# A change to a kernel

A Trainium2 kernel in Tile. Each change is traced through the code before it is run; then its result is given, and at the end why.

## The inputs

From the reference program:

~~~python
D_MODEL = 1024
BATCH = 1
SEQ = 512
DEPTH = 2
CTX_LEN = 256
GRID_W = 64
N_EVEN = (DEPTH + 1) // 2
N_ODD = DEPTH // 2
EPS = 1e-6
RET_HEADS = 4
RET_HEAD_DIM = D_MODEL // 8
RET_W = RET_HEADS * RET_HEAD_DIM
RET_CHUNK = 128
ROPE_BASE = 10000.0
ROPE_PAIRS = (RET_HEAD_DIM // 8, 3 * RET_HEAD_DIM // 16, 3 * RET_HEAD_DIM // 16)
CONV_CH = D_MODEL // 2
CONV_K = 31
EVEN_IN = 4 * RET_W + 2 * CONV_CH
EVEN_MIX = RET_W + CONV_CH
POOL_CH = D_MODEL // 2
POOL_WINDOWS = (2, 4, 8, 16)
POOL_GROUPS = len(POOL_WINDOWS)
POOL_GC = POOL_CH // POOL_GROUPS
SG_CH = D_MODEL // 2
SG_GROUPS = 4
SG_GC = SG_CH // SG_GROUPS
SG_CHUNK = 128
ODD_IN = POOL_CH + 2 * SG_CH
ODD_MIX = POOL_CH + SG_CH
D_FF = ((8 * D_MODEL // 3 + 255) // 256) * 256
kernel_name = 'hybrid_retention_conformer_pool_gmlp_prefix_dit'
_first_inputs = setup_inputs
_narrow_inputs = setup_inputs
~~~

The reference program's inputs, by name, type and shape:

~~~text
x: float32 [1, 512, 1024]
c: float32 [1, 1024]
ctx: float32 [1, 256, 1024]
c_ctx: float32 [1024]
ada_w: float32 [2, 1024, 6144]
ada_b: float32 [2, 6144]
norm_w: float32 [2, 2, 1024]
even_w_in: float32 [1, 1024, 3072]
even_w_out: float32 [1, 1024, 1024]
ret_decay_logit: float32 [1, 2, 4]
conv_dw_w: float32 [1, 31, 512]
conv_ln_w: float32 [1, 512]
conv_ln_b: float32 [1, 512]
odd_w_in: float32 [1, 1024, 1536]
odd_w_out: float32 [1, 1024, 1024]
pool_w: float32 [1, 4, 128, 128]
pool_scale: float32 [1, 512]
sg_ln_w: float32 [1, 512]
sg_ln_b: float32 [1, 512]
sg_w: float32 [1, 4, 128, 128]
sg_b: float32 [1, 4, 128]
ffn_w_gate: float32 [2, 1024, 2816]
ffn_w_up: float32 [2, 1024, 2816]
ffn_w_down: float32 [2, 2816, 1024]
final_norm_w: float32 [1024]
~~~

## The kernel

This version passes the check below. Parts that the changes do not touch are left out, as marked.

~~~python
from contextlib import ExitStack
import numpy as np
import concourse.bass as bass
import concourse.tile as tile
from concourse import mybir
from concourse._compat import with_exitstack
F32 = mybir.dt.float32
F32R = mybir.dt.float32r
BF16 = mybir.dt.bfloat16
AF = mybir.ActivationFunctionType
ALU = mybir.AluOpType
AX = mybir.AxisListType
P = 128
D = 1024
KD = 8
T = 512
C = 256
DEPTH = 2
NH = 4
CONV_K = 31
DFF = 2816
EPS = 1e-6
WINDOWS = (2, 4, 8, 16)
GRID_W = 64
HALVES = (slice(0, 256), slice(256, 512))
PAIRS = (16, 24, 24)
URGENT = 3000
AHEAD = 1500
EVEN_RATE = 0.2
ADA_RATE = 0.25
# ... lines 31 to 38 stand in the diff
V_NORM = 96
V_FIN = 128
V_CLW = 136
V_CLB = 140
V_PSC = 144
V_CW = 148
V_N = 272
K_ID = 0
K_EDGE = 128
K_LW = 154
K_N = 160
def edge_cols():
    cols = []
    for w in WINDOWS:
# ... lines 53 to 55 left out
        lo = np.clip(t - left, 0, T - 1)
        hi = np.clip(t + right, 0, T - 1)
# ... lines 58 to 60 left out
def shape_constants():
# ... lines 62 to 71 left out
    for lt in range(2):
# ... lines 73 to 84 left out
    ac = angles(np.arange(C), z, z)
    a = ax.T
    rope = [np.concatenate([np.cos(a), np.cos(a)], 0), np.concatenate([-np.sin(a), np.sin(a)], 0)]
    for f in (np.concatenate([np.cos(ac), np.cos(ac)], 1), np.concatenate([-np.sin(ac), np.sin(ac)], 1)):
        rope += [f[:P], f[P:]]
    rope.append(np.broadcast_to(np.arange(T), (P, T)))
    rope = np.ascontiguousarray(np.concatenate(rope, 1).astype(np.float32))
    return k, lin, rope
@with_exitstack
def trunk_kernel(ctx: ExitStack, tc: tile.TileContext, A, out: bass.AP):
    nc = tc.nc
    const = ctx.enter_context(tc.tile_pool(name="const", bufs=1))
# ... lines 97 to 103 stand in the diff
    def nm(s):
        cnt[0] += 1
        return f"{s}{cnt[0]}"
    def slot(dt=F32, cols=T):
        return act.tile([P, cols], dt, name=nm("a"), tag="act")
    def bank(kind="g"):
        pool = psum.get(kind, psum["g"])
        return pool.tile([P, 512], F32, name=nm("p" + kind), tag="p")
    def psum_pool(name, bufs):
        return tc.tile_pool(name=name, bufs=bufs, space=bass.MemoryType.PSUM)
    def sm(cols, tag, dt=F32):
        return small.tile([P, cols], dt, name=nm("s"), tag=tag)
    latest = [None]
    def noted(op):
        def f(**kw):
            latest[0] = op(**kw).ins
        return f
    TT = noted(nc.vector.tensor_tensor)
    TS = noted(nc.vector.tensor_scalar)
    STT = noted(nc.vector.scalar_tensor_tensor)
    ACT = nc.scalar.activation
# ... lines 125 to 133 stand in the diff
    ones = const.tile([P, P], F32, name="ones")
# ... lines 135 to 146 stand in the diff
    def place(piece):
        at = latest[0]
        if pace["place"]:
            with tc.issue_after(at):
                piece()
        else:
            piece()
        latest[0] = at
    def tick(us):
        if filler:
            pace["due"] += us * pace["rate"]
            while filler and pace["due"] >= filler[0][0]:
                cost, piece = filler.pop(0)
# ... lines 160 to 163 left out
    def drain(keep=0):
        while len(filler) > keep:
            place(filler.pop(0)[1])
    def split_w(raw, cols):
        hi = whl.tile([P, 1024], F32R, name=nm("wh"), tag="wh")
        lo = whl.tile([P, 1024], F32R, name=nm("wl"), tag="wl")
        ACT(out=hi[:, :cols], in_=raw, func=AF.Copy)
        nc.vector.tensor_tensor(out=lo[:, :cols], in0=raw, in1=hi[:, :cols].bitcast(F32), op=ALU.subtract)
        return hi, lo
    def load_w(w, k0, kn, c0, cn):
        per = 1024 // cn
        res = []
        with tc.high_priority(offset=AHEAD):
            for a in range(0, kn, per):
                n = min(kn - a, per)
                raw = wraw.tile([P, 1024], F32, name=nm("raw"), tag="raw")
                r0 = (k0 + a) * P
                nc.sync.dma_start(out=raw[:, :n * cn].rearrange("p (k c) -> p k c", c=cn),
                                  in_=w[r0:r0 + n * P, c0:c0 + cn].rearrange("(k p) c -> p k c", p=P))
                hi, lo = split_w(raw[:, :n * cn], n * cn)
# ... lines 184 to 189 stand in the diff
        with tc.high_priority(offset=AHEAD):
            for a, tag in ((0, "wh"), (2, "wl")):
                raw = whl.tile([P, 1024], F32, name=nm("wf"), tag=tag)
                r0 = (k0 + a) * P
                nc.sync.dma_start(out=raw.rearrange("p (k c) -> p k c", c=512),
                                  in_=w[r0:r0 + 2 * P, c0:c0 + 512].rearrange("(k p) c -> p k c", p=P))
                res += [raw[:, :512], raw[:, 512:]]
        return res
    def mm1(ps, L, R, first, last):
        nc.tensor.matmul(ps, L, R, start=first, stop=last)
        tick(4 * R.shape[1] / 2400)
    def out_proj(w, k0, rhs, gate, parts):
        W = [load_raw(w, k0, c0) for c0 in (0, 512)]
        for c in parts:
            for d in range(KD):
                s = slice((d % 4) * P, (d % 4 + 1) * P)
                ps = bank()[:, :c.stop - c.start]
                for k in range(4):
                    mm1(ps, W[d // 4][k][:, s], rhs[k][:, c], k == 0, k == 3)
                STT(out=xT[d][:, c], in0=ps, scalar=gate[:, d:d + 1], in1=xT[d][:, c], op0=ALU.mult, op1=ALU.add)
    def split(src, cols=T, hi_eng="act"):
        hi = slot(F32R)
        lo = slot(F32R)
        if hi_eng == "act":
            ACT(out=hi[:, :cols], in_=src, func=AF.Copy)
        else:
            nc.vector.tensor_copy(out=hi[:, :cols], in_=src)
        TT(out=lo[:, :cols], in0=src, in1=hi[:, :cols].bitcast(F32), op=ALU.subtract)
        return hi[:, :cols], lo[:, :cols]
    def mm3(ps, L, R, first, last):
        (lh, ll), (rh, rl) = L, R
        nc.tensor.matmul(ps, lh, rl, start=first, stop=False)
        nc.tensor.matmul(ps, lh, rh, start=False, stop=False)
        nc.tensor.matmul(ps, ll, rh, start=False, stop=last)
        tick(3 * rh.shape[1] / 2400)
    def gemm(w, kn, c0, ntile, rhs, evac, k0=0):
        cn = ntile * P
        per = 1024 // cn
        ps = [bank() for _ in range(ntile)]
# ... lines 229 to 239 left out
        W = load_w(w, 0, KD, c0, 512)
# ... lines 241 to 251 left out
    def gemm_last(w, k0, rhs, gate):
        W = [load_w(w, k0, 4, c0, 512) for c0 in (0, 512)]
        for c in HALVES:
            for d in range(KD):
                s = slice((d % 4) * P, (d % 4 + 1) * P)
                ps = bank()
                for k in range(4):
                    hi, lo = W[d // 4][k]
                    mm3(ps[:, :256], (hi[:, s], lo[:, s]), (rhs[k][0][:, c], rhs[k][1][:, c]), k == 0, k == 3)
                STT(out=xT[d][:, c], in0=ps[:, :256], scalar=gate[:, d:d + 1], in1=xT[d][:, c],
                    op0=ALU.mult, op1=ALU.add)
    def gemm_acc(w, k0, kn, rhs, gate):
        for half in range(2):
            def ev(i, ps):
# ... lines 266 to 301 stand in the diff
        res = []
        for k in range(KD):
            t = tiles[k] if in_place else slot()
            TT(out=t[:, :n], in0=tiles[k], in1=pb, op=ALU.mult)
            res.append(t[:, :n])
        return res
    def modulated(t, acol, scol, dst=None):
        n = t.shape[1]
        ACT(out=t, in_=t, func=AF.Identity, scale=acol, bias=scol)
        if dst is None and n == T:
            return split(t, n)
        if dst is None:
            both = slot(F32R)
            dst = both[:, :n], both[:, n:2 * n]
        ACT(out=dst[0], in_=t, func=AF.Copy)
        TT(out=dst[1], in0=t, in1=dst[0].bitcast(F32), op=ALU.subtract)
        return dst
# ... lines 319 to 329 left out
        o = V_NORM + (2 * l + i) * 8
        STT(out=a, in0=scale, scalar=1.0, in1=vec[:, o:o + 8], op0=ALU.add, op1=ALU.mult)
        return a
    mods = {}
    araw = [None]
    def row_dot(raw, row, dst, last=True):
        STT(out=raw if last else dump, in0=raw, scalar=1.0, in1=row, op0=ALU.mult, op1=ALU.mult, accum_out=dst)
    def ada(l, m):
        acc = const.tile([P, KD], F32, name=nm("acc"))
        md = const.tile([P, KD], F32, name=nm("mod"))
# ... lines 340 to 346 stand in the diff
                if d == KD - 1:
                    o = V_ADAB + 48 * l + 8 * m
                    TT(out=md, in0=acc, in1=vec[:, o:o + 8], op=ALU.add)
            return f
        return [(1.2, piece(d)) for d in range(KD)]
    def even_start(pool):
        w_in = A["even_w_in"]
# ... lines 354 to 360 stand in the diff
            return raws
        crow = []
        for i in range(2):
# ... lines 364 to 415 stand in the diff
            ACT(out=t, in_=ps[4 + i], func=AF.Sigmoid)
# ... lines 417 to 439 stand in the diff
        for i in range(4):
            u = dpool.tile([P, PW], F32, name=f"u{i}")
            nc.vector.memset(u[:, :W2], 0.0)
# ... lines 443 to 448 stand in the diff
                    cv[i] = slot()
                wcol = cwc[:, i * CONV_K + j:i * CONV_K + j + 1]
                src = up[i][:, j:j + T]
                if j == 0:
                    ACT(out=cv[i], in_=src, func=AF.Copy, scale=wcol)
# ... lines 454 to 493 stand in the diff
            nc.sync.dma_start(out=rope_x[i], in_=A["rope"][:, i * T:(i + 1) * T])
        nc.sync.dma_start(out=rope_c, in_=A["rope"][:, 2 * T:2 * T + 2 * C])
        trow = slot()
        nc.sync.dma_start(out=trow, in_=A["rope"][:, 2 * T + 2 * C:])
        lin = dpool.tile([P, 896], F32, name="lin")
        nc.sync.dma_start(out=lin, in_=A["lin"])
        def rope(ps, n, cosT, sinT):
            a = slot()
            b = slot()
            ACT(out=b[0:64, :n], in_=ps[64:128, :n], func=AF.Copy)
            ACT(out=b[64:128, :n], in_=ps[0:64, :n], func=AF.Copy)
            TT(out=a[:, :n], in0=ps[:, :n], in1=cosT, op=ALU.mult)
# ... lines 506 to 511 stand in the diff
            s = slice(i * P, (i + 1) * P)
            ps = bank()
# ... lines 514 to 519 stand in the diff
            ps = bank()
            for k in range(KD):
                mm3(ps, (hc[k][0][:, s], hc[k][1][:, s]), W[k], k == 0, k == KD - 1)
            a = slot()
            b = slot()
            pv, av, bv = (t.rearrange("p (h f e) -> p h f e", h=NH, f=2) for t in (ps, a, b))
            for f in range(2):
                ACT(out=bv[:, :, f, :], in_=pv[:, :, 1 - f, :], func=AF.Copy)
            for t, src, o in ((a, ps, 0), (b, b, 2 * P)):
                tab = rope_c[:, o + j * P:o + (j + 1) * P].unsqueeze(1).broadcast_to([P, NH, P])
                TT(out=t.rearrange("p (h e) -> p h e", h=NH), in0=src.rearrange("p (h e) -> p h e", h=NH),
# ... lines 531 to 546 stand in the diff
            ps = bank()
            for k in range(KD):
                mm3(ps, (hc[k][0][:, s], hc[k][1][:, s]), W[k], k == 0, k == KD - 1)
            vd = [slot() for _ in range(2)]
            for d in range(2):
                for h in range(NH):
                    hs = slice(h * P, (h + 1) * P)
                    ACT(out=vd[d][:, hs], in_=ps[:, hs], func=AF.Copy, scale=lw[:, j, d, h:h + 1])
            vc.append(vd)
        scl = float(P) ** -0.5
        S = []
        for g in range(2):
            ps = bank()
            for h in range(2 * g, 2 * g + 2):
                hs = slice(h * P, (h + 1) * P)
                for d in range(2):
                    o = (h % 2) * 256 + d * P
                    for j in range(2):
                        nc.tensor.matmul(ps[:, o:o + P], kc[j][:, hs], vc[j][d][:, hs], start=(j == 0), stop=(j == 1))
# ... lines 566 to 581 stand in the diff
            TS(out=t2[:, mid], in0=lin[:, mid], scalar1=1.0, scalar2=nlg[:, 4 + h:5 + h], op0=ALU.add, op1=ALU.mult)
            STT(out=t2[:, mid], in0=lin[:, mid], scalar=lg[:, h:h + 1], in1=t2[:, mid], op0=ALU.mult, op1=ALU.min)
            ACT(out=t2[:, mid], in_=t2[:, mid], func=AF.Exp)
# ... lines 585 to 590 stand in the diff
                nc.tensor.matmul(pmn, ones, cv[i], start=(i == 0), stop=(i == 3))
            xc = []
            for i in range(4):
                t = slot()
                STT(out=t, in0=pmn, scalar=-1.0 / 512, in1=cv[i], op0=ALU.mult, op1=ALU.add)
                xc.append(t)
            pb = rstd_bcast(sumsq(xc), 1.0 / 512)
            conv_cat = []
            for i in range(4):
                TT(out=xc[i], in0=xc[i], in1=pb, op=ALU.mult)
                t = slot()
                ACT(out=t, in_=xc[i], func=AF.Silu, scale=vec[:, V_CLW + i:V_CLW + i + 1],
# ... lines 603 to 649 stand in the diff
        w_in = A["odd_w_in"]
        a = scale_vec(mods[(1, 1)], 1, 0)
        hx, second = norm_mod_x(a, mods[(1, 0)])
        bcr = [slot() for _ in range(3)]
        for i in range(3):
            nc.scalar.dma_start(out=bcr[i], in_=A["rows"][i:i + 1, :].partition_broadcast(P))
        sgw = slot()
        nc.scalar.dma_start(out=sgw, in_=A["sg_wT"])
        plw = slot()
        nc.scalar.dma_start(out=plw.rearrange("p (g d) -> p g d", g=4),
                            in_=A["pool_w"].rearrange("g c d -> c g d"))
# ... lines 661 to 766 left out
    with tc.tile_pool(name="start", bufs=1) as pool, psum_pool("psS", 8) as psum["g"]:
        even = even_start(pool)
    with psum_pool("psEg", 4) as psum["g"], psum_pool("psEm", 4) as psum["m"]:
        with tc.tile_pool(name="even", bufs=1) as pool:
# ... lines 771 to 773 left out
    with tc.tile_pool(name="ada", bufs=1) as pool:
        araw[0] = pool
# ... lines 776 to 781 left out
        drain()
    with tc.tile_pool(name="odd", bufs=1) as pool:
# ... lines 784 to 786 left out
        with tc.high_priority(offset=URGENT):
# ... lines 788 to 801 left out
    def cols(v):
        return v.reshape(-1, P).T
    vec = np.concatenate([
        cols(f["ada_b"]), cols(f["norm_w"]), cols(f["final_norm_w"]), cols(f["conv_ln_w"][0]),
        cols(f["conv_ln_b"][0]), cols(f["pool_scale"][0]),
        f["conv_dw_w"][0].T.reshape(4, P, CONV_K).transpose(1, 0, 2).reshape(P, 4 * CONV_K),
    ], 1)
    kst, lin, rope = shape_constants()
# ... lines 810 to 829 left out
    A = {n: nc.dram_tensor(f"in_{n}", a.shape, F32, kind="ExternalInput").ap() for n, a in arrays.items()}
# ... lines 831 to 835 left out
~~~

## The check

Each version is built for the chip and then run in the instruction-level simulator with its race detector on. The run must end, and the outputs must be finite and agree with the reference within bounds. A version can fail by a data race, a semaphore race, a deadlock, NaN or inf, wrong values, a read of memory that it has not written, or a refusal by the build. The simulator fills memory that was never written with NaN and refuses most reads of bytes that still belong to an earlier tile. Tile gives a tile its slot at its first write; tiles of one tag take their slots in the order in which the code first writes them, while other ready work may be reordered; a deadlock over slots is found when the kernel is built.

## Change 1, to the kernel above

~~~diff
--- before.py
+++ after.py
@@ -31,8 +31,19 @@
 PLACE_EVEN = False
 PLACE_FFN = True
 START_BUFS = 6
-LAG = 3
-OWN = 3
+ACT_SLOTS = 46
+WARM0 = 1
+WARM1 = 0
+WARM2 = 0
+HOLD = 3
+AR_BUFS = 2
+R_ENG = 'act'
+PE_TILES = 1
+PE_EVERY = 1
+TAKES = (1, 1, 0, 0, 2)
+DEEP = 3
+KEEP = 36
+ADA_AT = 3
 BANKS_G = 6
 PIECES = (8, 6, 4, 4)
 V_ADAB = 0
@@ -97,7 +108,7 @@
     xres = ctx.enter_context(tc.tile_pool(name="xres", bufs=1))
     wraw = ctx.enter_context(tc.tile_pool(name="wraw", bufs=4))
     whl = ctx.enter_context(tc.tile_pool(name="whl", bufs=5))
-    act = ctx.enter_context(tc.tile_pool(name="act", bufs=45))
+    act = ctx.enter_context(tc.tile_pool(name="act", bufs=ACT_SLOTS))
     small = ctx.enter_context(tc.tile_pool(name="small", bufs=4))
     psum = {}
     cnt = [0]
@@ -125,9 +136,7 @@
     GTS = nc.gpsimd.tensor_scalar
     GTT = nc.gpsimd.tensor_tensor
     vec = const.tile([P, V_N], F32, name="vec")
-    nc.scalar.dma_start(out=vec, in_=A["vec"])
     kst = const.tile([P, K_N], F32, name="kst")
-    nc.scalar.dma_start(out=kst, in_=A["kst"])
     lgz = const.tile([P, 8], F32, name="lgz")
     nc.scalar.dma_start(out=lgz, in_=A["ret_decay_logit"].partition_broadcast(P))
     ident = kst[:, K_ID:K_ID + P]
@@ -135,12 +144,17 @@
     nc.vector.memset(ones, 1.0)
     mhalf = const.tile([P, 4], F32, name="mhalf")
     nc.vector.memset(mhalf, -0.5)
+    eps = const.tile([P, 1], F32, name="eps")
+    nc.vector.memset(eps, EPS)
+    first = const.tile([P, 4], F32, name="first")
+    ACT(out=first, in_=mhalf, func=AF.Silu)
     dump = const.tile([P, D], BF16, name="dump")
     xT = []
     for k in range(KD):
         x = xres.tile([P, T], F32, name=f"x{k}")
         nc.sync.dma_start(out=x, in_=A["xT"][k * P:(k + 1) * P, :])
         xT.append(x)
+    nc.sync.dma_start(out=kst, in_=A["kst"])
     cbx = const.tile([P, D], F32, name="cbx")
     filler = []
     pace = {"rate": 0.0, "due": 0.0, "place": PLACE_EVEN}
@@ -184,6 +198,16 @@
                 for k in range(n):
                     s = slice(k * cn, (k + 1) * cn)
                     res.append((hi[:, s], lo[:, s]))
+        return res
+    def load_slots(w, k0, c0):
+        res = []
+        with tc.high_priority(offset=AHEAD):
+            for a in range(0, KD, 2):
+                raw = wraw.tile([P, 1024], F32, name=nm("raw"), tag="raw")
+                r0 = (k0 + a) * P
+                nc.sync.dma_start(out=raw.rearrange("p (k c) -> p k c", c=512),
+                                  in_=w[r0:r0 + 2 * P, c0:c0 + 512].rearrange("(k p) c -> p k c", p=P))
+                res += [split(raw[:, :512]), split(raw[:, 512:])]
         return res
     def load_raw(w, k0, c0):
         res = []
@@ -266,36 +290,44 @@
                 d = half * 4 + i
                 STT(out=xT[d], in0=ps, scalar=gate[:, d:d + 1], in1=xT[d], op0=ALU.mult, op1=ALU.add)
             gemm(w, kn, half * 512, 4, rhs, ev, k0=k0)
-    def rstd_bcast(ss, mean_scale, diag=None):
+    def rstd_diag(ss, mean_scale, eng="dve"):
         n = ss.shape[1]
         nt = n // P
         p4 = bank("m")
         for j in range(nt):
             nc.tensor.matmul(p4[:, j:j + 1], ss[:, j * P:(j + 1) * P], ones[:, 0:1], start=True, stop=True)
-        v = sm(4, "v")
-        TS(out=v[:, :nt], in0=p4[:, :nt], scalar1=mean_scale, scalar2=EPS, op0=ALU.mult, op1=ALU.add)
+        v = sm(4, "v")[:, :nt]
+        if eng == "act":
+            ACT(out=v, in_=p4[:, :nt], func=AF.Identity, scale=mean_scale, bias=eps)
+        else:
+            TS(out=v, in0=p4[:, :nt], scalar1=mean_scale, scalar2=EPS, op0=ALU.mult, op1=ALU.add)
         r = sm(4, "r")
-        nc.gpsimd.tensor_tensor(out=r[:, :nt], in0=v[:, :nt], in1=mhalf[:, :nt], op=ALU.pow)
+        nc.gpsimd.tensor_tensor(out=r[:, :nt], in0=v, in1=mhalf[:, :nt], op=ALU.pow)
         dg = slot()
         for j in range(nt):
             dj = dg[:, j * P:(j + 1) * P]
-            if diag != "act":
+            if eng == "act":
+                ACT(out=dj, in_=ident, func=AF.Copy, scale=r[:, j:j + 1])
+            else:
                 TS(out=dj, in0=ident, scalar1=r[:, j:j + 1], scalar2=None, op0=ALU.mult)
-            else:
-                ACT(out=dj, in_=ident, func=AF.Copy, scale=r[:, j:j + 1])
-        pb = bank("m")
-        nc.tensor.matmul(pb[:, :n], ones, dg[:, :n], start=True, stop=True)
-        return pb[:, :n]
+        return dg[:, :n]
+    def spread(dg, kind="m"):
+        pb = bank(kind)[:, :dg.shape[1]]
+        nc.tensor.matmul(pb, ones, dg, start=True, stop=True)
+        return pb
+    def rstd_bcast(ss, mean_scale, eng="dve"):
+        return spread(rstd_diag(ss, mean_scale, eng))
     def sumsq(tiles):
         n = tiles[0].shape[1]
-        ss = None
+        sums = []
         for t in tiles:
-            q = slot()
-            ACT(out=q[:, :n], in_=t, func=AF.Square)
-            if ss is not None:
-                TT(out=q[:, :n], in0=ss[:, :n], in1=q[:, :n], op=ALU.add)
-            ss = q
-        return ss[:, :n]
+            q = slot()[:, :n]
+            ACT(out=q, in_=t, func=AF.Square)
+            if len(sums) == 2:
+                TT(out=q, in0=sums.pop(0), in1=q, op=ALU.add)
+            sums.append(q)
+        TT(out=sums[1], in0=sums[0], in1=sums[1], op=ALU.add)
+        return sums[1]
     def normed(tiles, in_place=False):
         n = tiles[0].shape[1]
         pb = rstd_bcast(sumsq(tiles), 1.0 / D)
@@ -340,7 +372,7 @@
         mods[(l, m)] = md
         def piece(d):
             def f():
-                raw = araw[0].tile([P, D], F32, name=nm("ar"), tag="ar", bufs=2)
+                raw = araw[0].tile([P, D], F32, name=nm("ar"), tag="ar", bufs=AR_BUFS)
                 r0 = m * D + d * P
                 nc.sync.dma_start(out=raw, in_=A["ada_wT"][l, r0:r0 + P, :])
                 row_dot(raw, cbx, acc[:, d:d + 1])
@@ -354,7 +386,10 @@
         def load_ada(k):
             raws = []
             for m in range(2):
-                raw = pool.tile([P, D], F32, name=nm("ar"), tag="ar", bufs=START_BUFS)
+                if k < HOLD:
+                    raw = pool.tile([P, D], F32, name=nm("ar"), tag="ar", bufs=START_BUFS)
+                else:
+                    raw = whl.tile([P, D], F32, name=nm("ar"), tag=("wh", "wl")[m])
                 r0 = m * D + k * P
                 nc.sync.dma_start(out=raw, in_=A["ada_wT"][0, r0:r0 + P, :])
                 raws.append(raw)
@@ -364,52 +399,121 @@
             cr = pool.tile([P, D], F32, name=nm("ar"), tag="ar", bufs=START_BUFS)
             nc.gpsimd.dma_start(out=cr[0:1, :], in_=A["c2"][i:i + 1, :])
             crow.append(cr)
-        raws = [load_ada(0)]
-        ssx = sumsq(xT)
+        raws = []
+        wrs = []
+        def load_wr(k):
+            wr = wraw.tile([P, D], F32, name=nm("raw"), tag="raw")
+            nc.sync.dma_start(out=wr, in_=w_in[k * P:(k + 1) * P, 2048:3072])
+            wrs.append(wr)
+        cacc = const.tile([P, 2, KD], F32, name="cacc")
+        acol = const.tile([P, KD], F32, name="acol")
+        xacc = const.tile([P, 2, KD], F32, name="xacc")
+        adab = vec[:, V_ADAB:V_ADAB + 16].rearrange("p (m d) -> p m d", m=2)
         cbc = pool.tile([P, D], F32, name="cbc")
-        for i, cb in enumerate((cbx, cbc)):
+        hx = []
+        last_act = None
+        def warm(n, rhs):
+            ps = bank()
+            for _ in range(n):
+                nc.tensor.matmul(ps[:, :256], ones, rhs[:, :256], start=True, stop=True)
+        def c_rows(i, cb):
             for j in range(2):
                 s = slice(j * T, (j + 1) * T)
                 ps = bank()
                 nc.tensor.matmul(ps, ones[0:1, :], crow[i][0:1, s], start=True, stop=True)
-                ACT(out=cb[:, s], in_=ps, func=AF.Silu)
-        pb = rstd_bcast(ssx, 1.0 / D, "dve")
-        cacc = const.tile([P, 2, KD], F32, name="cacc")
-        acol = const.tile([P, KD], F32, name="acol")
-        xacc = const.tile([P, 2, KD], F32, name="xacc")
-        adab = vec[:, V_ADAB:V_ADAB + 16].rearrange("p (m d) -> p m d", m=2)
+                yield lambda s=s, ps=ps: ACT(out=cb[:, s], in_=ps, func=AF.Silu)
+        def dots(k, m):
+            row_dot(raws[k][m], cbx, xacc[:, m, k:k + 1], last=False)
+        def cols(k):
+            TT(out=xacc[:, :, k:k + 1], in0=xacc[:, :, k:k + 1], in1=adab[:, :, k:k + 1], op=ALU.add)
+            STT(out=acol[:, k:k + 1], in0=xacc[:, 1, k:k + 1], scalar=1.0, in1=vec[:, V_NORM + k:V_NORM + k + 1],
+                op0=ALU.add, op1=ALU.mult)
+        def hi_of(src):
+            hi = slot(F32R)
+            nonlocal last_act
+            last_act = ACT(out=hi, in_=src, func=AF.Copy).ins
+            return hi
+        def lo_of(src, hi):
+            lo = slot(F32R)
+            TT(out=lo, in0=src, in1=hi.bitcast(F32), op=ALU.subtract)
+            return lo
         def ctx_dots(k):
             for m in range(2):
                 row_dot(raws[k][m], cbc, cacc[:, m, k:k + 1])
-        hx = []
-        ps = [bank() for _ in range(8)]
-        for k in range(KD):
-            wr = wraw.tile([P, D], F32, name=nm("raw"), tag="raw")
-            nc.sync.dma_start(out=wr, in_=w_in[k * P:(k + 1) * P, 2048:3072])
-            if k:
-                raws.append(load_ada(k))
-            for m in range(2):
-                row_dot(raws[k][m], cbx, xacc[:, m, k:k + 1], last=False)
-            TT(out=xacc[:, :, k:k + 1], in0=xacc[:, :, k:k + 1], in1=adab[:, :, k:k + 1], op=ALU.add)
-            STT(out=acol[:, k:k + 1], in0=xacc[:, 1, k:k + 1], scalar=1.0, in1=vec[:, V_NORM + k:V_NORM + k + 1],
-                op0=ALU.add, op1=ALU.mult)
-            t = slot()
-            TT(out=t, in0=xT[k], in1=pb, op=ALU.mult)
-            hx.append(modulated(t, acol[:, k:k + 1], xacc[:, 0, k:k + 1]))
-            if k < OWN:
-                hi, lo = split_w(wr, D)
-                W = [(hi[:, :T], lo[:, :T]), (hi[:, T:], lo[:, T:])]
-            else:
-                W = [split(wr[:, :T]), split(wr[:, T:])]
-            for i in (4, 5, 6, 7, 0, 1, 2, 3):
-                hi, lo = W[i // 4]
-                s = slice((i % 4) * P, (i % 4 + 1) * P)
-                mm3(ps[i], (hi[:, s], lo[:, s]), hx[k], k == 0, k == KD - 1)
-            if k >= LAG:
-                ctx_dots(k - LAG)
-        for k in range(KD - LAG, KD):
-            ctx_dots(k)
-        TT(out=cacc, in0=cacc, in1=adab, op=ALU.add)
+        raws.append(load_ada(0))
+        nc.sync.dma_start(out=vec, in_=A["vec"])
+        load_wr(0)
+        with tc.manual_schedule(engines={mybir.EngineType.DVE, mybir.EngineType.Activation, mybir.EngineType.PE}):
+            sums = []
+            for k in range(KD):
+                q = slot()
+                ACT(out=q, in_=xT[k], func=AF.Square)
+                warm(WARM0, xT[k])
+                if len(sums) == 2:
+                    TT(out=q, in0=sums.pop(0), in1=q, op=ALU.add)
+                sums.append(q)
+                if k == 4:
+                    rows = list(c_rows(0, cbx))
+            for f in rows:
+                f()
+            TT(out=sums[1], in0=sums[0], in1=sums[1], op=ALU.add)
+            p4 = bank()
+            for j in range(4):
+                nc.tensor.matmul(p4[:, j:j + 1], sums[1][:, j * P:(j + 1) * P], ones[:, 0:1], start=True, stop=True)
+            dots(0, 0)
+            v = sm(4, "v")
+            TS(out=v, in0=p4[:, :4], scalar1=1.0 / D, scalar2=EPS, op0=ALU.mult, op1=ALU.add)
+            r = sm(4, "r")
+            nc.gpsimd.tensor_tensor(out=r, in0=v, in1=mhalf, op=ALU.pow)
+            rows = list(c_rows(1, cbc))
+            warm(WARM1, xT[0])
+            dots(0, 1)
+            dg = slot()
+            for j in range(4):
+                dj = dg[:, j * P:(j + 1) * P]
+                if j % 2:
+                    ACT(out=dj, in_=ident, func=AF.Copy, scale=r[:, j:j + 1])
+                else:
+                    TS(out=dj, in0=ident, scalar1=r[:, j:j + 1], scalar2=None, op0=ALU.mult)
+            pb = bank()
+            nc.tensor.matmul(pb, ones, dg, start=True, stop=True)
+            warm(WARM2, xT[0])
+            cols(0)
+            rb = slot()
+            ps = [bank() for _ in range(8)]
+            for k in range(KD):
+                wh = [hi_of(wrs[k][:, :T]), hi_of(wrs[k][:, T:])]
+                if k:
+                    dots(k, 1)
+                    cols(k)
+                else:
+                    W = [(wh[0], lo_of(wrs[k][:, :T], wh[0]))]
+                t = slot()
+                TT(out=t, in0=xT[k], in1=rb if k else pb, op=ALU.mult)
+                ACT(out=t, in_=t, func=AF.Identity, scale=acol[:, k:k + 1], bias=xacc[:, 0, k:k + 1])
+                th = hi_of(t)
+                if k:
+                    W = [(wh[0], lo_of(wrs[k][:, :T], wh[0]))]
+                else:
+                    ACT(out=rb, in_=pb, func=AF.Copy)
+                W.append((wh[1], lo_of(wrs[k][:, T:], wh[1])))
+                if k < KD - 1:
+                    raws.append(load_ada(k + 1))
+                    load_wr(k + 1)
+                    if k:
+                        dots(k + 1, 0)
+                hx.append((th, lo_of(t, th)))
+                if k == 0:
+                    dots(1, 0)
+                for i in (4, 5, 6, 7, 0, 1, 2, 3):
+                    hi, lo = W[i // 4]
+                    s = slice((i % 4) * P, (i % 4 + 1) * P)
+                    mm3(ps[i], (hi[:, s], lo[:, s]), hx[k], k == 0, k == KD - 1)
+                if k == 0:
+                    for f in rows:
+                        f()
+            held = latest[0]
+            held_act = last_act
         us = []
         for i in range(4):
             t = slot()
@@ -417,23 +521,19 @@
             us.append(t)
         for i in range(4):
             TT(out=us[i], in0=ps[i], in1=us[i], op=ALU.mult)
-        return hx, us, cacc
-    def even_layer(dpool, hx, us, cacc):
+        def ctx_cols():
+            with tc.issue_after(held):
+                for k in range(KD):
+                    ctx_dots(k)
+            TT(out=cacc, in0=cacc, in1=adab, op=ALU.add)
+            return cacc
+        return hx, us, ctx_cols, held, held_act
+    def even_layer(dpool, hx, us, ctx_cols, held, held_act):
         araw[0] = dpool
         w_in = A["even_w_in"]
         w_out = A["even_w_out"]
         W2 = CONV_K // 2
         PW = T + 2 * W2
-        cT = []
-        for k in range(0, KD, 2):
-            c = slot()
-            nc.sync.dma_start(out=c.rearrange("p (k t) -> p k t", k=2),
-                              in_=A["ctxT"][k * P:(k + 2) * P, :].rearrange("(k p) t -> p k t", p=P))
-            cT += [c[:, :C], c[:, C:]]
-        ac = const.tile([P, KD], F32, name="ac")
-        STT(out=ac, in0=cacc[:, 1, :], scalar=1.0, in1=vec[:, V_NORM:V_NORM + 8], op0=ALU.add, op1=ALU.mult)
-        tcx = normed(cT, True)
-        hc = [modulated(tcx[k], ac[:, k:k + 1], cacc[:, 0, k:k + 1]) for k in range(KD)]
         cwc = vec[:, V_CW:V_CW + 4 * CONV_K]
         cv = [None] * 4
         up = []
@@ -443,6 +543,33 @@
             nc.vector.memset(u[:, W2 + T:], 0.0)
             ACT(out=u[:, W2:W2 + T], in_=us[i], func=AF.Copy)
             up.append(u)
+        cwh = const.tile([P, CONV_K], F32R, name="cwh")
+        ACT(out=cwh, in_=cwc[:, :CONV_K], func=AF.Copy)
+        cwl = const.tile([P, CONV_K], F32, name="cwl")
+        TT(out=cwl, in0=cwc[:, :CONV_K], in1=cwh.bitcast(F32), op=ALU.subtract)
+        uh = dpool.tile([P, PW], F32R, name="uh")
+        ACT(out=uh, in_=up[0], func=AF.Copy)
+        ul = dpool.tile([P, PW], F32R, name="ul")
+        TT(out=ul, in0=up[0], in1=uh.bitcast(F32), op=ALU.subtract)
+        pcv = bank("m")
+        pe_left = list(range(0, CONV_K, 2))
+        def pe_taps(n):
+            for _ in range(min(n, len(pe_left))):
+                j0 = pe_left.pop(0)
+                js = range(j0, min(CONV_K, j0 + 2))
+                dg = slot(F32R)
+                for n, j in enumerate(js):
+                    for o, col in ((0, cwh.bitcast(F32)), (P, cwl)):
+                        ACT(out=dg[:, 2 * P * n + o:2 * P * n + o + P], in_=ident, func=AF.Copy, scale=col[:, j:j + 1])
+                for n, j in enumerate(js):
+                    d = slice(2 * P * n, 2 * P * n + P), slice(2 * P * n + P, 2 * P * n + 2 * P)
+                    first, last = j == 0, j == CONV_K - 1
+                    nc.tensor.matmul(pcv, dg[:, d[0]], ul[:, j:j + T], start=first, stop=False)
+                    nc.tensor.matmul(pcv, dg[:, d[0]], uh[:, j:j + T], start=False, stop=False)
+                    nc.tensor.matmul(pcv, dg[:, d[1]], uh[:, j:j + T], start=False, stop=last)
+            if n and not pe_left and cv[0] is None:
+                cv[0] = slot()
+                ACT(out=cv[0], in_=pcv, func=AF.Copy)
         def tap(i, j):
             def f():
                 if j == 0:
@@ -454,40 +581,40 @@
                 else:
                     STT(out=cv[i], in0=src, scalar=wcol, in1=cv[i], op0=ALU.mult, op1=ALU.add)
             return f
-        filler.extend((0.6, tap(i, j)) for j in range(CONV_K) for i in range(4))
-        filler.extend(ada(0, 2))
-        pace["rate"] = EVEN_RATE
-        lg = const.tile([P, 8], F32, name="lg")
-        z1 = sm(8, "z1")
-        TS(out=z1, in0=lgz, scalar1=-1.0, scalar2=None, op0=ALU.mult)
-        TT(out=z1, in0=z1, in1=lgz, op=ALU.min)
-        e = sm(8, "z2")
-        ACT(out=e, in_=z1, func=AF.Exp)
-        d2 = sm(8, "z3")
-        GTS(out=d2, in0=e, scalar1=2.0, scalar2=None, op0=ALU.add)
-        nc.vector.reciprocal(out=d2, in_=d2)
-        sv = sm(8, "z4")
-        GTT(out=sv, in0=e, in1=d2, op=ALU.mult)
-        s2 = sm(8, "z5")
-        GTT(out=s2, in0=sv, in1=sv, op=ALU.mult)
-        pl = sm(8, "z6")
-        GTS(out=pl, in0=s2, scalar1=2.0 / 17, scalar2=2.0 / 15, op0=ALU.mult, op1=ALU.add)
-        for n in (13, 11, 9, 7, 5, 3, 1):
-            GTT(out=pl, in0=pl, in1=s2, op=ALU.mult)
-            GTS(out=pl, in0=pl, scalar1=2.0 / n, scalar2=None, op0=ALU.add)
-        GTT(out=pl, in0=pl, in1=sv, op=ALU.mult)
-        STT(out=lg, in0=lgz, scalar=0.0, in1=pl, op0=ALU.min, op1=ALU.subtract)
-        nlg = const.tile([P, 8], F32, name="nlg")
-        GTS(out=nlg, in0=lg, scalar1=-1.0, scalar2=None, op0=ALU.mult)
-        lw = const.tile([P, 2, 2, 4], F32, name="lw")
-        for lt in range(2):
-            for d in range(2):
-                k0 = K_LW + 2 * lt + d
-                GTS(out=lw[:, lt, d, :], in0=lg[:, 4 * d:4 * d + 4], scalar1=kst[:, k0:k0 + 1], scalar2=None,
-                   op0=ALU.mult)
-        ACT(out=lw, in_=lw, func=AF.Exp)
-        xb = const.tile([P, 4], F32, name="xb")
-        GTS(out=xb, in0=lg[:, 4:8], scalar1=float(T - 1), scalar2=None, op0=ALU.mult)
+        with tc.issue_after(held), tc.issue_after(held_act):
+            lg = const.tile([P, 8], F32, name="lg")
+            z1 = sm(8, "z1")
+            TS(out=z1, in0=lgz, scalar1=-1.0, scalar2=None, op0=ALU.mult)
+            TT(out=z1, in0=z1, in1=lgz, op=ALU.min)
+            z0 = sm(8, "z0")
+            TS(out=z0, in0=lgz, scalar1=0.0, scalar2=None, op0=ALU.min)
+            e = sm(8, "z2")
+            ACT(out=e, in_=z1, func=AF.Exp)
+            d2 = sm(8, "z3")
+            GTS(out=d2, in0=e, scalar1=2.0, scalar2=None, op0=ALU.add)
+            nc.vector.reciprocal(out=d2, in_=d2)
+            sv = sm(8, "z4")
+            GTT(out=sv, in0=e, in1=d2, op=ALU.mult)
+            s2 = sm(8, "z5")
+            GTT(out=s2, in0=sv, in1=sv, op=ALU.mult)
+            pl = sm(8, "z6")
+            GTS(out=pl, in0=s2, scalar1=-2.0 / 17, scalar2=-2.0 / 15, op0=ALU.mult, op1=ALU.add)
+            for n in (13, 11, 9, 7, 5, 3, 1):
+                GTT(out=pl, in0=pl, in1=s2, op=ALU.mult)
+                GTS(out=pl, in0=pl, scalar1=-2.0 / n, scalar2=None, op0=ALU.add)
+            GTT(out=pl, in0=pl, in1=sv, op=ALU.mult)
+            GTT(out=lg, in0=z0, in1=pl, op=ALU.add)
+            nlg = const.tile([P, 8], F32, name="nlg")
+            GTS(out=nlg, in0=lg, scalar1=-1.0, scalar2=None, op0=ALU.mult)
+            lw = const.tile([P, 2, 2, 4], F32, name="lw")
+            for lt in range(2):
+                for d in range(2):
+                    k0 = K_LW + 2 * lt + d
+                    GTS(out=lw[:, lt, d, :], in0=lg[:, 4 * d:4 * d + 4], scalar1=kst[:, k0:k0 + 1], scalar2=None,
+                       op0=ALU.mult)
+            ACT(out=lw, in_=lw, func=AF.Exp)
+            xb = const.tile([P, 4], F32, name="xb")
+            GTS(out=xb, in0=lg[:, 4:8], scalar1=float(T - 1), scalar2=None, op0=ALU.mult)
         rope_x = [slot() for _ in range(2)]
         rope_c = slot()
         for i in range(2):
@@ -506,6 +633,40 @@
             TT(out=b[:, :n], in0=b[:, :n], in1=sinT, op=ALU.mult)
             TT(out=a[:, :n], in0=a[:, :n], in1=b[:, :n], op=ALU.add)
             return a
+        Q = []
+        def ev_q(i, ps):
+            Q.append(rope(ps, T, rope_x[0], rope_x[1]))
+            pe_taps(PE_EVERY)
+        W = load_slots(w_in, 0, 0)
+        for i in range(NH):
+            s = slice(i * P, (i + 1) * P)
+            ps = bank()
+            for k in range(KD):
+                mm3(ps, (W[k][0][:, s], W[k][1][:, s]), hx[k], k == 0, k == KD - 1)
+            ev_q(i, ps)
+        cT = []
+        for k in range(0, KD, 2):
+            c = slot()
+            nc.sync.dma_start(out=c.rearrange("p (k t) -> p k t", k=2),
+                              in_=A["ctxT"][k * P:(k + 2) * P, :].rearrange("(k p) t -> p k t", p=P))
+            cT += [c[:, :C], c[:, C:]]
+        cacc = ctx_cols()
+        taps = [(0.6, tap(i, j)) for j in range(CONV_K) for i in range(1, 4)]
+        for n, piece in enumerate(ada(0, 2)):
+            taps.insert(20 + n * (ADA_AT + 1), piece)
+        filler.extend(taps)
+        pace["rate"] = EVEN_RATE
+        sg = []
+        def ev_g(i, ps):
+            t = slot()
+            ACT(out=t, in_=ps, func=AF.Silu)
+            sg.append(t)
+            pe_taps(PE_EVERY)
+        gemm(w_in, KD, 1536, 4, hx, ev_g)
+        ac = const.tile([P, KD], F32, name="ac")
+        STT(out=ac, in0=cacc[:, 1, :], scalar=1.0, in1=vec[:, V_NORM:V_NORM + 8], op0=ALU.add, op1=ALU.mult)
+        tcx = normed(cT, True)
+        hc = [modulated(tcx[k], ac[:, k:k + 1], cacc[:, 0, k:k + 1]) for k in range(KD)]
         W = load_w(w_in, 0, KD, 512, 512)
         kx = []
         for i in range(NH):
@@ -514,6 +675,7 @@
             for k in range(KD):
                 mm3(ps, (W[k][0][:, s], W[k][1][:, s]), hx[k], k == 0, k == KD - 1)
             kx.append(rope(ps, T, rope_x[0], rope_x[1]))
+            pe_taps(PE_EVERY)
         kc = []
         for j in range(2):
             s = slice(j * P, (j + 1) * P)
@@ -531,16 +693,9 @@
                    in1=tab, op=ALU.mult)
             TT(out=a, in0=a, in1=b, op=ALU.add)
             kc.append(a)
+            pe_taps(PE_EVERY)
+        pe_taps(16)
         W = load_w(w_in, 0, KD, 1024, 512)
-        vt = []
-        for j in range(4):
-            s = slice(j * P, (j + 1) * P)
-            ps = bank()
-            for k in range(KD):
-                mm3(ps, (hx[k][0][:, s], hx[k][1][:, s]), W[k], k == 0, k == KD - 1)
-            v = slot()
-            ACT(out=v, in_=ps, func=AF.Copy)
-            vt.append(v)
         vc = []
         for j in range(2):
             s = slice(j * P, (j + 1) * P)
@@ -566,16 +721,6 @@
             t = slot()
             ACT(out=t, in_=ps, func=AF.Copy, scale=scl)
             S += [t[:, :256], t[:, 256:]]
-        Q = []
-        def ev_q(i, ps):
-            Q.append(rope(ps, T, rope_x[0], rope_x[1]))
-        W = load_w(w_in, 0, KD, 0, 512)
-        for i in range(NH):
-            s = slice(i * P, (i + 1) * P)
-            ps = bank()
-            for k in range(KD):
-                mm3(ps, (W[k][0][:, s], W[k][1][:, s]), hx[k], k == 0, k == KD - 1)
-            ev_q(i, ps)
         def decay(h):
             t2 = dpool.tile([P, 896], F32, name=nm("dm"), tag="dm", bufs=2)
             mid = slice(384, 512)
@@ -585,6 +730,28 @@
             ACT(out=t2[:, 512:], in_=lin[:, 512:], func=AF.Exp, scale=lg[:, h:h + 1])
             ACT(out=t2[:, :384], in_=lin[:, :384], func=AF.Exp, scale=nlg[:, 4 + h:5 + h], bias=nlg[:, 4 + h:5 + h])
             return t2
+        def inter_exp(h, d):
+            x = slot()
+            if d == 0:
+                ACT(out=x, in_=trow, func=AF.Exp, scale=lg[:, h:h + 1], bias=lg[:, h:h + 1])
+            else:
+                ACT(out=x, in_=trow, func=AF.Exp, scale=nlg[:, 4 + h:5 + h], bias=xb[:, h:h + 1])
+            return [x]
+        def inter_mul(h, xi):
+            for x in xi:
+                TT(out=x, in0=x, in1=Q[h], op=ALU.mult)
+        dx = [decay(0), decay(1)]
+        xi = [inter_exp(0, 0) + inter_exp(0, 1)]
+        inter_mul(0, xi[0])
+        vt = []
+        for j in range(4):
+            s = slice(j * P, (j + 1) * P)
+            ps = bank()
+            for k in range(KD):
+                mm3(ps, (hx[k][0][:, s], hx[k][1][:, s]), W[k], k == 0, k == KD - 1)
+            v = slot()
+            ACT(out=v, in_=ps, func=AF.Copy)
+            vt.append(v)
         def conv_norm():
             pmn = bank("m")
             for i in range(4):
@@ -603,47 +770,93 @@
                     bias=vec[:, V_CLB + i:V_CLB + i + 1])
                 conv_cat.append(t)
             return conv_cat
-        ret = []
-        for h in range(NH):
-            dx = decay(h)
-            hs = slice(h * P, (h + 1) * P)
-            py = bank("m")
+        def score(n):
+            h, j = divmod(n, 4)
+            psc = bank("m")
+            nc.tensor.matmul(psc, kx[h][:, j * P:(j + 1) * P], Q[h], start=True, stop=True)
+            return psc
+        def take(n):
+            for _ in range(min(n, len(filler))):
+                filler.pop(0)[1]()
+        def ret_norm(h, y, y2):
+            dg = yield from rstd_steps(y2, 1.0 / P)
+            pb = spread(dg, "g")
+            yield
+            TT(out=y, in0=y, in1=pb, op=ALU.mult)
+            TT(out=y, in0=y, in1=sg[h], op=ALU.mult)
+            yield
+        def rstd_steps(ss, mean_scale):
+            p4 = bank("g")
             for j in range(4):
-                psc = bank("m")
-                nc.tensor.matmul(psc, kx[h][:, j * P:(j + 1) * P], Q[h], start=True, stop=True)
-                m = slot()
-                STT(out=m, in0=psc, scalar=scl, in1=dx[:, 384 - P * j:384 - P * j + T], op0=ALU.mult, op1=ALU.mult)
-                nc.tensor.matmul(py, vt[j][:, hs], m, start=(j == 0), stop=False)
-            for d in range(2):
-                xi = slot()
-                if d == 0:
-                    ACT(out=xi, in_=trow, func=AF.Exp, scale=lg[:, h:h + 1], bias=lg[:, h:h + 1])
-                else:
-                    ACT(out=xi, in_=trow, func=AF.Exp, scale=nlg[:, 4 + h:5 + h], bias=xb[:, h:h + 1])
-                TT(out=xi, in0=xi, in1=Q[h], op=ALU.mult)
-                nc.tensor.matmul(py, S[h][:, d * P:(d + 1) * P], xi, start=False, stop=(d == 1))
-            y = slot()
-            ACT(out=y, in_=py, func=AF.Copy)
-            y2 = slot()
-            ACT(out=y2, in_=y, func=AF.Square)
-            pb = rstd_bcast(y2, 1.0 / P)
-            TT(out=y, in0=y, in1=pb, op=ALU.mult)
-            ret.append(y)
-        sg = []
-        def ev_g(i, ps):
-            t = slot()
-            ACT(out=t, in_=ps, func=AF.Silu)
-            sg.append(t)
-        gemm(w_in, KD, 1536, 4, hx, ev_g)
+                nc.tensor.matmul(p4[:, j:j + 1], ss[:, j * P:(j + 1) * P], ones[:, 0:1], start=True, stop=True)
+            v = sm(4, "v")
+            ACT(out=v, in_=p4[:, :4], func=AF.Identity, scale=mean_scale, bias=eps)
+            r = sm(4, "r")
+            nc.gpsimd.tensor_tensor(out=r, in0=v, in1=mhalf, op=ALU.pow)
+            yield
+            dg = slot()
+            for j in range(4):
+                ACT(out=dg[:, j * P:(j + 1) * P], in_=ident, func=AF.Copy, scale=r[:, j:j + 1])
+            return dg
         ret_cat = []
-        for h in range(NH):
-            TT(out=ret[h], in0=ret[h], in1=sg[h], op=ALU.mult)
-            ret_cat.append(ret[h])
+        pe_taps(16)
+        drain(KEEP)
+        with tc.manual_schedule(engines={mybir.EngineType.DVE, mybir.EngineType.Activation, mybir.EngineType.PE}):
+            sc = [score(n) for n in range(DEEP)]
+            norm = iter(())
+            for h in range(NH):
+                hs = slice(h * P, (h + 1) * P)
+                py = bank("g")
+                for j in range(4):
+                    m = slot()
+                    STT(out=m, in0=sc.pop(0), scalar=scl, in1=dx[h][:, 384 - P * j:384 - P * j + T],
+                        op0=ALU.mult, op1=ALU.mult)
+                    if 4 * h + j + DEEP < 4 * NH:
+                        sc.append(score(4 * h + j + DEEP))
+                    nc.tensor.matmul(py, vt[j][:, hs], m, start=(j == 0), stop=False)
+                    if h + 1 < NH:
+                        if j == 0:
+                            xi.append(inter_exp(h + 1, 0))
+                        elif j == 1:
+                            xi[h + 1] += inter_exp(h + 1, 1)
+                        elif j == 2:
+                            inter_mul(h + 1, xi[h + 1])
+                    next(norm, None)
+                    take(TAKES[j])
+                for d in range(2):
+                    nc.tensor.matmul(py, S[h][:, d * P:(d + 1) * P], xi[h][d], start=False, stop=(d == 1))
+                y = slot()
+                ACT(out=y, in_=py, func=AF.Copy)
+                y2 = slot()
+                ACT(out=y2, in_=y, func=AF.Square)
+                if h + 2 < NH:
+                    dx.append(decay(h + 2))
+                take(TAKES[4])
+                norm = ret_norm(h, y, y2)
+                ret_cat.append(y)
+            W = [load_raw(w_out, 0, c0) for c0 in (0, 512)]
+            next(norm)
+            ps = [bank() for _ in range(4)]
+            for k in range(4):
+                if k == 3:
+                    list(norm)
+                for i in range(4):
+                    mm1(ps[i], W[0][k][:, i * P:(i + 1) * P], ret_cat[k], k == 0, k == 3)
+                if k in (0, 1):
+                    next(norm)
+        def put(d, ps):
+            STT(out=xT[d], in0=ps, scalar=mods[(0, 2)][:, d:d + 1], in1=xT[d], op0=ALU.mult, op1=ALU.add)
+        for d in range(4):
+            put(d, ps[d])
         drain()
         conv_cat = conv_norm()
         filler.extend(ada(0, 3) + ada(0, 4))
         pace["rate"] = 0.5
-        out_proj(w_out, 0, ret_cat, mods[(0, 2)], (slice(0, T),))
+        for d in range(4, 8):
+            ps = bank()
+            for k in range(4):
+                mm1(ps, W[1][k][:, (d - 4) * P:(d - 3) * P], ret_cat[k], k == 0, k == 3)
+            put(d, ps)
         drain()
         out_proj(w_out, 4, conv_cat, mods[(0, 2)], HALVES)
     def odd_layer(dpool):
~~~

### Trace

1. Inventory, in diff order.
 - Constants: ACT_SLOTS 46, HOLD 3, DEEP 3, KEEP 36, TAKES; START_BUFS stays 6.
 - Pool "act" goes from 45 to 46 slots. The DMAs of `vec` and `kst` move to sync. New `eps` and `first` tiles.
 - `load_slots` puts split weights in 16 "act" slots.
 - `rstd_diag`, `spread(dg, kind)` and `sumsq` are rewritten (a rolling two-sum).
 - even_start: manual per-engine order, raws of k>=3 in whl tags wh/wl, warm matmuls, `rb`; `ctx_dots` deferred into a closure.
 - even_layer: PE convolution of channel tile 0 in bank `pcv` ("m"), Q first, then gate, context, K, V. The retention loop is rewritten with generators, and four output banks `ps` are followed by `put`.

2. New constants. `vec` is written by `nc.sync.dma_start(out=vec...)`, traced before `cols(0)`, its first reader. `kst` is loaded before `ident` is read. `eps` and `mhalf` have memsets. ACT with `bias=eps` has a [P,1] SBUF operand and may read PSUM. The pow on GpSimd uses only SBUF `v`, `mhalf` and `r`. All are legal.

3. `sumsq` with 8 tiles: q0 and q1 are appended; q2 += q0, giving [q1,q2]; q3 += q1; and so on to q7 += q5, leaving [q6,q7]. The last TT adds the two chains, so every square is counted once. even_start repeats the same form.

4. Start PSUM, 8 banks. Each warm bank has one matmul and no reader. WARM1 and WARM2 are 0, so those tiles are never written and take no slot. Before the k=0 matmuls, two `rows` banks (cbc) and `pb` are live. ps[4],5,6,7,0 take the other five. ps[1] needs `pb` back, whose readers are the DVE product and `ACT(out=rb, in_=pb)`, both ahead of this point and independent of PE's later work. ps[2] and ps[3] need the `rows` banks. Their Silu ACTs are traced after the matmuls but on another queue, and they need only the crow matmuls. PE stalls and ACT goes on; if the named engines are ordered each by itself, there is no cycle.

5. Start SBUF. Tag "ar": two crow tiles plus raws 0 and 1 make 6. raws[2] needs the crow tiles back, and both are read by PE early. raws 3 to 7 take 5 "wh" and 5 "wl", exactly whl's 5 each. They stay until `ctx_dots`. Does anything want whl before that? Q uses `load_slots`, which takes wraw and "act". `gemm` comes after `ctx_cols()`. No cycle there.

6. Does `ctx_dots` read tiles of a closed pool? `cbc` and raws 0 to 2 belong to "start", whose `with` ends after `even_start(pool)`, yet `ctx_cols()` runs in even_layer after the `u` tiles of pool "even" are written. If pool release follows all accessors, the `u` memsets merely wait for the dots, which depend on `held` alone. If it follows only accessors traced before the exit, bytes are reused. The printed lines do not settle which; this stays open as a possible fault.

7. PE taps. `pe_left` has 16 entries (0,2,...,30). Calls of one: 4 in ev_q, 4 in ev_g, 4 for kx, 2 for kc, 14 in all. `pe_taps(16)` takes 28 and 30. The inner `for n, j` leaves n=0 after js=[30], so `if n and not pe_left` is false in that call. The second `pe_taps(16)`, before `drain(KEEP)`, runs no trip, has n=16, and copies `pcv` to cv[0]. The start flag is at j=0 and the stop at j=30. Windows reach 30+512=542=PW. The value is right.

8. "act" slots. With 16 hx, 16 W and 4 tables, the Q phase adds 4 Q, b and dg: 42. After W goes, at K's end: hx 16, tables 4, Q 4, sg 4, cv 3, hc 8, kx 4, plus b and dg: 45. At vc: hx 16, trow, Q 4, sg 4, cv 3, hc 8, kx 4, kc 2 is 42, plus vd 4 is 46. That fits exactly.

9. Decay arithmetic. The polynomial is negated throughout (-2/17, -2/15, then -2/n), and lg = z0 + pl*sv equals min(lgz,0) minus the former positive value. Same value. "dm" has 2 bufs: dx 0 and 1, then `decay(h + 2)` after head h's STTs, so the slot is free.

10. Retention loop, PSUM. "m" has 4 banks: 3 scores live, and each STT frees one around each new score; `pcv` is freed by its copy. "g" has 4 banks: `py` of head h, and `p4` and `pb` of the norm of head h-1, at most three. Trip h=1: j=0 runs the first `next(norm)` (`p4`), j=1 the second (`pb`, kind "g"), j=2 the two TTs, j=3 ends it. The same holds for h=2 and h=3.

11. The tail. After h=3, `norm = ret_norm(3, y, y2)`. `next(norm)` before the output matmuls is step one: `p4` in "g", read by ACT, then free. Then `ps = [bank() for _ in range(4)]`, kind "g". k=0: `mm1(ps[i], ..., ret_cat[0], True, False)` for i=0..3 writes all four tiles for the first time, so all four slots of `psum_pool("psEg", 4)` are taken. `py` of head 3 and `p4` must have given theirs up, which ACT's reads allow.

12. Still k=0: `if k in (0, 1): next(norm)` resumes after the yield in `rstd_steps`, builds `dg`, and runs `pb = spread(dg, "g")`. This is `bank("g")` and a matmul: a fifth live tile in the 4-slot tag. Can one of the four be freed? Each `ps[d]` is read by `put(d, ps[d])`, traced after the whole loop and needing the k=3 matmul. That matmul comes after the spread in PE's manual order. Also, by data, k=3 reads `ret_cat[3]`, which is `y` after `TT(out=y, in0=y, in1=pb)`, so it needs `pb` itself. The cycle is: pb's slot waits for put, put for the k=3 matmul, that for y, and y for pb.

13. Could another order escape it? Within one tag, first writes follow the code's order, so `pb` cannot take a slot before ps[0..3]. A fallback to another pool is closed by `psum.get(kind, psum["g"])`: "g" exists and has 4 banks. `BANKS_G = 6` is not what the printed pool line of the even phase uses. "m" is free then, but `spread(dg, "g")` names "g". The Trainium skill's PSUM page gives 8 banks per partition, and 4+4 uses all.

14. Remainder. The output columns 512..1023 take W[1] after the puts, and the `load_raw` pieces for both halves use 2 wh and 2 wl each, within 5. No trouble there.

15. Weighing. The pool lifetime of step 6 is only possible. The slot cycle of step 12 holds on every schedule and is met when the slots are assigned at build. The forecast is a deadlock over the "g" PSUM banks.

Verdict before the run: it deadlocks (chance of passing: 8 in 100).

### Result

The version deadlocked.

~~~text
DeadlockException: Deadlock detected!
Tile wh508_2460 (needed by I-2462, InstActivation from kernel.py::184) is waiting for a slot of tag 'wh' of pool 'whl' (bufs=5); all of that tag's slots are held by wf373_2024, wf375_2028, wf428_2225, wf430_2229, wh505_2454.
Tile raw557_2808 (needed by I-2809, InstDMACopy from kernel.py::195) is waiting for a slot of tag 'raw' of pool 'wraw' (bufs=4); all of that tag's slots are held by raw507_2458, raw510_2464, raw513_2470, raw553_2775.
Tile pg385_2055 (needed by I-2056, InstMatmult from kernel.py::316) is waiting for a slot of tag 'p' of pool 'psEg' (bufs=4); all of that tag's slots are held by pg380_2041, pg381_2042, pg382_2043, pg383_2044.
If the tiles on a line above must be live at the same time, raise bufs= for their tag or give some of them another tag.
  line 1045, in kernel: with tile.TileContext(nc) as tc:
~~~

## Trying a fix

Step 12 found it. The `psEg` line says so: `pg380_2041` to `pg383_2044` are the four `ps` tiles, and `pg385_2055` is head 3's `pb`. The `wh` and `raw` lines are later loads. Head 3's spread needs a bank of "m", whose scores are consumed.

~~~diff
--- before.py
+++ after.py
@@ -781,5 +781,5 @@
         def ret_norm(h, y, y2):
             dg = yield from rstd_steps(y2, 1.0 / P)
-            pb = spread(dg, "g")
+            pb = spread(dg, "m" if h == NH - 1 else "g")
             yield
             TT(out=y, in0=y, in1=pb, op=ALU.mult)
~~~

Head 3's `pb` now takes an "m" bank after all sixteen scores have been read and `pcv` has been copied, so the four `ps` tiles may keep "g" until `put`. Heads 0 to 2 stay as they were, with three scores live in "m". What remains is a fault that the deadlock hid: the closed "start" pool of step 6, or an "act" count in the convolution norm. The build got past the start phase, which makes a pass likely. Chance of passing: 85 in 100.

The patched version passed the check.

The run confirms that the slot cycle is gone, and the check found no second fault behind it; the patched version was not run on a chip. The patch cures the fault and keeps the overlap. "needs a bank of "m"" is too strong: finishing head 3's norm before `ps` would also do. "three scores live in "m"" is false at head 2's spread: after h=3, j=1 two are live.

## Why change 1 failed

The rule is that tiles of one tag are first written in code order, each taking a slot at that write. A tile therefore deadlocks when every slot of its tag is held by earlier tiles whose last use depends on it. The rule comes from the stated slot order and is what the build checks. Before the change, `rstd_bcast` took `bank("m")`, and `out_proj` ran after every head had been normalised.

On a chip. The build stops while the instructions are being ordered, so no program exists and nothing reaches a chip.

The trace in hindsight. Step 12 decided it, with step 13 closing the escape. Step 14's count holds: each `load_raw` call takes one `wh` and one `wl`, so the two halves together take 2 and 2, within 5. `out_proj(w_out, 4, ...)` adds 2 more of each, and full `wh` slots were only a consequence, since the patched version passes with those loads unchanged. Step 6 left open whether `ctx_dots` reads tiles of the closed pool "start" safely; the patched version keeps those lines and passes, so the check accepts them. Its words that the dots depend on `held` alone are false: they also need `cbc` and the raws. The count of 46 "act" slots in step 8 caused no failure either.

To carry over. When a normalisation is split into steps and interleaved with accumulating output tiles, count the first writes of the shared PSUM tag. If the accumulators fill the tag and their last matmul needs a tile still to be written under it, the slots deadlock.
